# A change to a kernel

A Trainium2 kernel in Tile for eight cores. Each change is traced through the code before it is run; then its result is given, and at the end why.

## The inputs

From the reference program:

~~~python
D_MODEL = 1024
BATCH = 1
SEQ = 256
DEPTH = 1
BLOCK = 128
A_GROUPS = 4
A_GROUP_DIM = 128
A_WIDTH = A_GROUPS * A_GROUP_DIM
B_HEADS = 4
B_QK_DIM = 64
B_V_DIM = 2 * B_QK_DIM
B_QK_WIDTH = B_HEADS * 2 * B_QK_DIM
B_WIDTH = B_HEADS * B_V_DIM
C_HEADS = 8
C_HEAD_DIM = 64
C_WIDTH = C_HEADS * C_HEAD_DIM
N_BRANCHES = 3
GATE_WIDTH = N_BRANCHES * D_MODEL
IN_SPLITS = (A_WIDTH, A_WIDTH, B_QK_WIDTH, B_QK_WIDTH, B_WIDTH, C_WIDTH, C_WIDTH, C_WIDTH, GATE_WIDTH)
IN_WIDTH = 2 * A_WIDTH + 2 * B_QK_WIDTH + B_WIDTH + 3 * C_WIDTH + GATE_WIDTH
N_EXPERTS = 16
N_GROUPS = 4
EXPERTS_PER_GROUP = N_EXPERTS // N_GROUPS
TOP_K = 2
D_FF_EXPERT = 512
EPS = 1e-6
kernel_name = "hybrid_gated_gmlp_diffattn_stickbreak_groupmoe"
_drawn_inputs = setup_float32
def setup_float32(seed: int = 0) -> dict:
    key = jax.random.key(0)
    ks = jax.random.split(key, 20)
    f32 = jnp.float32
    resid = (2 * DEPTH) ** -0.5
    nrm = lambda k, shape, s: jax.random.normal(k, shape, dtype=f32) * s
    return {
        "x": nrm(ks[0], (BATCH, SEQ, D_MODEL), 1.0),
        "norm_mix_gain": 1.0 + nrm(ks[1], (DEPTH, D_MODEL), 0.02),
        "w_in": nrm(ks[2], (DEPTH, D_MODEL, IN_WIDTH), D_MODEL ** -0.5),
        "gmlp_w_s": nrm(ks[3], (DEPTH, A_GROUPS, BLOCK, BLOCK), BLOCK ** -0.5),
        "gmlp_b_s": 1.0 + nrm(ks[4], (DEPTH, A_GROUPS, BLOCK), 0.02),
        "gmlp_v_gain": 1.0 + nrm(ks[5], (DEPTH, A_WIDTH), 0.02),
        "diff_lambda": nrm(ks[6], (DEPTH, 4, B_QK_DIM), 0.1),
        "diff_subln_gain": 1.0 + nrm(ks[7], (DEPTH, B_V_DIM), 0.02),
        "w_up_a": nrm(ks[8], (DEPTH, A_WIDTH, D_MODEL), A_WIDTH ** -0.5),
        "w_up_b": nrm(ks[9], (DEPTH, B_WIDTH, D_MODEL), B_WIDTH ** -0.5),
        "w_up_c": nrm(ks[10], (DEPTH, C_WIDTH, D_MODEL), C_WIDTH ** -0.5),
        "w_out": nrm(ks[11], (DEPTH, D_MODEL, D_MODEL), D_MODEL ** -0.5 * resid),
        "norm_ffn_gain": 1.0 + nrm(ks[12], (DEPTH, D_MODEL), 0.02),
        "router_w": nrm(ks[13], (D_MODEL, N_EXPERTS), D_MODEL ** -0.5),
        "router_bias": nrm(ks[14], (N_EXPERTS,), 0.01),
        "moe_w1": nrm(ks[15], (DEPTH, N_EXPERTS, D_MODEL, D_FF_EXPERT), D_MODEL ** -0.5),
        "moe_w3": nrm(ks[16], (DEPTH, N_EXPERTS, D_MODEL, D_FF_EXPERT), D_MODEL ** -0.5),
        "moe_w2": nrm(ks[17], (DEPTH, N_EXPERTS, D_FF_EXPERT, D_MODEL), D_FF_EXPERT ** -0.5 * resid),
        "final_gain": 1.0 + nrm(ks[18], (D_MODEL,), 0.02),
    }
def setup_float32(seed=0):
    import zlib
    import numpy as np
    out = dict(_drawn_inputs(seed))
    spreads = {}
    factors = {'norm_mix_gain': 2.781,
     'gmlp_b_s': 19.294,
     'gmlp_v_gain': 27.903,
     'final_gain': 24.51,
     'diff_lambda': 5.671,
     'diff_subln_gain': 64.0,
     'norm_ffn_gain': 8.0,
     'router_bias': 4.012}
    for name, (base, spread) in spreads.items():
        noise = np.random.default_rng([zlib.crc32(name.encode()), seed]).standard_normal(out[name].shape)
        drawn = base * np.exp(spread * noise) if base else spread * noise
        out[name] = __import__('jax').numpy.asarray(drawn.astype(out[name].dtype))
    for name, factor in factors.items():
        out[name] = (out[name] * factor).astype(out[name].dtype)
    return out
def setup_inputs():
    return {k: jnp.asarray(v).astype(jnp.bfloat16) for k, v in setup_float32(0).items()}
~~~

## The kernel

This version passes the check below. Parts that the changes do not touch are left out, as marked.

~~~python
import math
import ml_dtypes
import numpy as np
import concourse.bass as bass
from concourse import mybir
BF = mybir.dt.bfloat16
F32 = mybir.dt.float32
I32 = mybir.dt.int32
AF = mybir.ActivationFunctionType
OP = mybir.AluOpType
AX = mybir.AxisListType
GRP = [list(range(8))]
ALL = ("core_a", "core_b", "hbm")
PAIR = ("core_a", "core_b")
NEG = -1.0e30
EPS = 1e-6
LAMBDA_INIT = 0.2
DEPTH = 3
WARM0 = 8
NG = (6, 4, 0)
def input_shard_spec():
    return {
        "gmlp_w_s": (None, PAIR, None, None),
        "gmlp_b_s": (None, PAIR, None),
        "gmlp_v_gain": (None, ALL),
        "w_up_a": (None, None, ALL),
        "w_up_b": (None, None, ALL),
        "w_up_c": (None, None, ALL),
        "w_out": (None, None, ALL),
        "router_w": (ALL, None),
        "moe_w1": (None, PAIR, None, "hbm"),
        "moe_w3": (None, PAIR, None, "hbm"),
        "moe_w2": (None, PAIR, "hbm", None),
    }
def _tables():
    bf = ml_dtypes.bfloat16
    i = np.arange(128)
    lt = (i[:, None] < i[None, :]).astype(np.float32)
    sel = np.zeros((128, 64), np.float32)
    for j in range(2):
        sel[i, 32 * j + 16 * j + i % 16] = 1.0
    shared_bf = np.concatenate(
        [
            np.eye(128),
            lt,
            np.ones((128, 128)),
            np.where(lt > 0, 0.0, NEG),
            (i[:, None] <= i[None, :]).astype(np.float32),
            sel,
            -1000.0 * np.eye(128),
        ],
        axis=1,
    ).astype(bf)
    neg4 = np.where(np.arange(4)[None, :] < np.arange(4)[:, None], -1e-20, 0.0).reshape(1, 16)
    shared_f = np.concatenate(
        [
            np.eye(128),
            -(i[:, None] >= i[None, :]).astype(np.float32),
            -np.ones((128, 128)),
            np.broadcast_to(i[None, :] - 1000.0, (128, 128)),
            np.broadcast_to(neg4, (128, 16)),
            (i[:, None] % 32 == i[None, :] % 32).astype(np.float32),
        ],
        axis=1,
    ).astype(np.float32)
    bias = np.zeros((8, 128, 256), np.float32)
    own = np.zeros((8, 128, 64), np.float32)
    thr = np.zeros((8, 128, 4), np.float32)
    for c in range(8):
        slope = 2.0 ** (-2.0 * (c // 2 + 1))
        q = (c % 2) * 128 + i[:, None]
        k = np.arange(256)[None, :]
        bias[c] = np.where(k <= q, -slope * (q - k), NEG)
        t = np.arange(32)
        own[c, 32 * (c % 4) + t, 32 * (c // 4) + t] = 1.0
        thr[c, :, : c // 2] = -1e-20
    mine = np.concatenate([bias, own, thr], axis=2).astype(bf)
    return shared_bf, shared_f, mine.reshape(8 * 128, -1)
def kernel(tc, ins, outs):
    nc = tc.nc
    out = outs[0]
    V, S, G, T = nc.vector, nc.scalar, nc.gpsimd, nc.tensor
    tb_bf, tb_f, tb_mine = _tables()
    d_bf = nc.inline_tensor(tb_bf, name="tbl_bf")
    d_f = nc.inline_tensor(tb_f, name="tbl_f")
    d_mine = nc.inline_tensor(tb_mine, name="tbl_mine")
    NM = tb_mine.shape[1]
# ... lines 88 to 91 left out
    half_t = nc.tensor.partition_id() % 2
    grp_g = nc.gpsimd.partition_id() // 2
    from contextlib import ExitStack
    with ExitStack() as es:
# ... lines 96 to 98 left out
        def bank(shape, name, dt=F32):
            return psb.tile(shape, dt, name=name, tag="bank")
        def st(shape, name, dt=F32, tag=None):
            if tag is None:
                return sb.tile(shape, dt, name=name)
            return sb.tile(shape, dt, name=name, tag=tag)
# ... lines 105 to 108 left out
        idt = st([128, 128], "idt", BF)
        idb = idt[:]
        prm1 = st([8, 128], "prm1", BF)
        rg = st([1, 4], "rg", BF)
        nc.sync.dma_start(idb, d_bf[:, 0:128])
        nc.scalar.dma_start(prm1[:], ins["norm_mix_gain"][0].rearrange("(k p) -> k p", p=128))
        nc.sync.dma_start(x_sb[:, 0, :], xin[:, 0, :])
        nc.scalar.dma_start(x_sb[:, 1, :], xin[:, 1, :])
        w_in = ins["w_in"][0].rearrange("(k p) n -> p k n", p=128)
        def load_in(dst, off):
            n = dst.shape[-1]
            nc.sync.dma_start(dst, w_in[:, :, bass.ds(off, n)])
# ... lines 121 to 127 left out
        load_in(w_cqk[:, :, 0:64], 2560 + pid * 64)
        load_in(w_cqk[:, :, 64:128], 3072 + pid * 64)
        load_in(w_bq[:], 1024 + hd * 128)
        load_in(w_v[:, :, 64:192], 2048 + hd * 128)
        load_in(w_v[:, :, 0:64], 512 + pid * 64)
        load_in(w_v[:, :, 192:256], 3584 + pid * 64)
        load_in(w_v[:, :, 256:320], pid * 64)
        mine = st([128, NM], "mine", BF)
        nc.sync.dma_start(mine[:], d_mine[bass.ds(pid * 128, 128), :])
        ssva = st([128, 8, 2], "ssva")
        cm0 = tc.collective(replica_groups=GRP, shared_outs=[ssva[:]], sems=1)
        c0c = cm0.__enter__()
        cbf = st([128, 832], "cbf", BF)
        nc.gpsimd.dma_start(cbf[:, 128:832], d_bf[:, 128:832])
        ltb, oneb, maskc, leb = (cbf[:, k * 128 : (k + 1) * 128] for k in range(1, 5))
        selb = [cbf[:, 640:672], cbf[:, 672:704]]
        nidb = cbf[:, 704:832]
        prm = st([32, 128], "prm", BF)
        V.memset(prm[:], 0.0)
        ws_sb = st([128, 128], "ws_sb", BF)
        nc.gpsimd.dma_start(ws_sb[:], ins["gmlp_w_s"][0, 0])
        nc.gpsimd.dma_start(prm[8:16, :], ins["norm_ffn_gain"][0].rearrange("(k p) -> k p", p=128))
        nc.gpsimd.dma_start(prm[16:17, :], ins["diff_subln_gain"][:, :])
        nc.gpsimd.dma_start(prm[19:20, :], ins["gmlp_b_s"][0])
        vg = st([128, 64], "vg", BF)
        nc.gpsimd.dma_start(vg[:], ins["gmlp_v_gain"][:, :].broadcast_to([128, 64]))
        lam_sb = st([128, 256], "lam_sb", BF)
        nc.gpsimd.dma_start(lam_sb[:], ins["diff_lambda"][:, :, :].rearrange("a b c -> a (b c)").broadcast_to([128, 256]))
        nc.sync.dma_start(prm[17:18, :], ins["norm_ffn_gain"][:, bass.ds(pid * 128, 128)])
        for b in range(3):
# ... lines 158 to 160 left out
        SYNC = mybir.DependencyInfo(mybir.DependencyClass.Sync, mybir.DependencyReason.DATA)
        def bg(dst, src, after=None):
            d = nc.sync.dma_start(dst, src)
            if after is not None:
                tc.add_manual_dep(d.ins, after.ins.name, SYNC, reason="leave the queues to the exchange")
            if len(chain) >= depth[0]:
                tc.add_manual_dep(d.ins, chain[-depth[0]].ins.name, SYNC, reason="few weight loads in flight")
            chain.append(d)
# ... lines 169 to 177 left out
        rb = st([128, 16], "rb", BF)
        nc.sync.dma_start(rb[:], ins["router_bias"][:].unsqueeze(0).broadcast_to([128, 16]))
        w_ac = st([128, 8, 128], "w_ac", BF)
        bg(w_ac[0:64], ins["w_up_a"][0].rearrange("(r p) n -> p r n", p=64))
# ... lines 182 to 199 left out
        for c in range(4):
            moe.append((fg[32 * c : 32 * c + 32, :], ins["final_gain"][256 * c : 256 * c + 256].unsqueeze(0).broadcast_to([32, 256])))
        moe_it = iter(moe)
        def load_moe(n, after=None):
            for _ in range(n):
                p = next(moe_it, None)
                if p is not None:
                    bg(p[0], p[1], after)
                    after = None
        load_moe(NG[0])
        epsc = st([128, 1], "epsc")
        V.memset(epsc[:], EPS)
# ... lines 212 to 219 left out
        def rsqrt(dst, src_ms, n):
            G.tensor_tensor(dst, src_ms, nhalf[:, 0:n], op=OP.pow)
        def keep_warm(n, cols=512, after=None):
            if n:
                wp = bank([128, 512], "wp")
                for i in range(n):
                    m = T.matmul(wp[:, 0:cols], wz[:, 0:128], wz[:, 0:cols], start=True, stop=True)
                    if i == 0 and after is not None:
                        tc.add_manual_dep(m.ins, after.ins.name, mybir.DependencyInfo(mybir.DependencyClass.Sync, mybir.DependencyReason.DATA), reason="keep the array's clock up")
# ... lines 229 to 241 left out
        S.activation(warm[:], epsc[:], AF.Exp)
        S.activation(junk[:], x_sb[:, 0, :], AF.Square, accum_out=ssx[:, 0:1])
        V.scalar_tensor_tensor(junkx[:], x_sb[:, 1, :], 1.0, x_sb[:, 1, :], OP.mult, OP.mult, accum_out=ssx[:, 1:2])
        xh = st([128, 8, 256], "xh", BF)
        xl = st([128, 8, 256], "xl", BF)
        xps = [bank([128, 2, 256], f"xp{q}", BF) for q in range(4)]
        for j in range(2):
            for k in range(8):
                T.transpose(xps[k // 2][:, k % 2, j * 128 : (j + 1) * 128], x_sb[:, j, k * 128 : (k + 1) * 128], idb)
        p_bk = bank([128, 256], "p_bk")
        p_c = bank([128, 256], "p_c")
        p_bq = bank([128, 128], "p_bq")
        korder = (0, 2, 1, 3, 4, 6, 5, 7)
        def bq_mm(n):
            k = korder[n]
            for h, xx in enumerate((xh, xl)):
                T.matmul(p_bq[:], w_bq[:, k], xx[:, k, bass.ds(half_t * 128, 128)], start=(h == 0 and n == 0), stop=(h == 1 and n == 7))
        def c_mm(n):
            k = korder[n]
            for h, xx in enumerate((xh, xl)):
                T.matmul(p_c[:], w_cqk[:, k], xx[:, k], start=(h == 0 and n == 0), stop=(h == 1 and n == 7))
        LAG = 3
        for n, k in enumerate(korder):
            S.activation(xh[:, k], xps[k // 2][:, k % 2], AF.Copy, scale=gmix[:, k : k + 1])
            V.scalar_tensor_tensor(xl[:, k], xps[k // 2][:, k % 2], gmix[:, k : k + 1], xh[:, k], OP.mult, OP.subtract)
            for h, xx in enumerate((xh, xl)):
# ... lines 268 to 270 left out
        msx = st([128, 2], "msx")
        G.tensor_scalar(msx[:], ssx[:], 1.0 / 1024, EPS, OP.mult, OP.add)
        rsx = st([128, 2], "rsx")
        rsqrt(rsx[:], msx[:], 2)
# ... lines 275 to 277 left out
        rbp = bank([128, 256], "rbp")
        T.matmul(rbp[:], onef[:], dgx[:].rearrange("p j t -> p (j t)"), start=True, stop=True)
        rB = st([128, 256], "rB")
        S.copy(rB[:], rbp[:])
        for n in range(8 - LAG, 8):
            c_mm(n)
# ... lines 284 to 287 left out
        def proj_T(ps, w, ks=range(8)):
            for k in ks:
                for h, xx in enumerate((xh, xl)):
                    m = T.matmul(ps, w[:, k], xx[:, k], start=(h == 0 and k == 0), stop=(h == 1 and k == 7))
            return m
        rq = st([128, 128], "rq")
        V.tensor_scalar(rq[:], rB[:, bass.ds(half_v * 128, 128)], 0.125, None, OP.mult)
        bk = st([128, 256], "bk")
        bq = st([128, 128], "bq")
        V.tensor_tensor(bq[:], p_bq[:], rq[:], op=OP.mult)
        V.tensor_tensor(bk[:], p_bk[:], rB[:], op=OP.mult)
        rB8 = st([64, 256], "rB8")
        G.tensor_scalar(rB8[:], rB[0:64], 0.125, None, OP.mult)
        ntri = st([128, 128], "ntri")
        G.tensor_scalar(ntri[:], ltb, -1.0, None, OP.add)
        G.tensor_copy(regw[:, 1:2], wz[0:1, bass.ds(grp_g, 1)])
        HG = [st([128, 4, 128], f"HG{f}", BF) for f in range(2)]
        for f in range(2):
            G.memset(HG[f][:], 0.0)
        y1 = [st([128, 2, 256], f"y1{c}", BF) for c in range(4)]
        for c in range(4):
            G.memset(y1[c][:], 0.0)
        p_v = [bank([128, 192], f"p_v{j}") for j in range(2)]
        def v_mm(j, ps, cs):
            for k in range(8):
                for h, xx in enumerate((xh, xl)):
                    T.matmul(ps, xx[:, k, j * 128 : (j + 1) * 128], w_v[:, k, cs], start=(h == 0 and k == 0), stop=(h == 1 and k == 7))
        va = st([128, 2, 64], "va")
        ug = st([128, 2, 64], "ug")
        vb = st([128, 2, 128], "vb")
        vc = st([128, 2, 64], "vc")
        ssv = st([128, 2], "ssv")
        junk2 = st([128, 64], "junk2")
        v_mm(0, p_v[0][:], slice(0, 192))
        sbp = [bank([128, 256], "sbp0"), bank([128, 256], "sbp1")]
        for m in range(2):
            T.matmul(sbp[m][:], bq[64 * m : 64 * m + 64, :], bk[64 * m : 64 * m + 64, :], start=True, stop=False)
        for m in range(2):
            T.matmul(sbp[m][:], idb, mine[:, 0:256], start=False, stop=True)
        wsp = bank([128, 128], "wsp", BF)
        T.transpose(wsp[:], ws_sb[:], idb)
        pp = bank([128, 32], "pp", BF)
        T.transpose(pp[:], prm[:], idb[0:32, 0:32])
        lss = st([128, 2], "lss")
        for m in range(2):
            V.scalar_tensor_tensor(junk2[:], lam_sb[:, m * 128 : m * 128 + 64], 1.0, lam_sb[:, m * 128 + 64 : m * 128 + 128], OP.mult, OP.mult, accum_out=lss[:, m : m + 1])
        cq = st([64, 256], "cq")
        ck = st([64, 256], "ck")
# ... lines 336 to 343 left out
        for m in range(2):
            V.reduce_max(nmx[:, m : m + 1], sbp[m][:], axis=AX.X, negate=True)
            S.activation(eb[m][:], sbp[m][:], AF.Exp, bias=nmx[:, m : m + 1], accum_out=ssm[:, m : m + 1])
        v_mm(1, p_v[1][:], slice(0, 192))
        p_w = bank([128, 2, 128], "p_w")
        v_mm(0, p_w[:, 0], slice(192, 320))
        S.activation(warm[:], epsc[:], AF.Gelu_apprx_tanh)
        nlam = st([128, 1], "nlam")
        V.scalar_tensor_tensor(nlam[:], lex[:, 1:2], -LAMBDA_INIT, lex[:, 0:1], OP.add, OP.subtract)
        rsm = st([128, 2], "rsm")
        V.reciprocal(rsm[:], ssm[:])
# ... lines 355 to 358 left out
        ab = st([128, 256], "ab")
        V.scalar_tensor_tensor(ab[:], eb[0][:], rsm[:, 0:1], e1s[:], OP.mult, OP.add)
        abp = bank([128, 2, 128], "abp")
        for kt in range(2):
# ... lines 363 to 372 left out
        for j in range(2):
            S.activation(va[:, j], p_v[j][:, 0:64], AF.Gelu_apprx_tanh, scale=rsx[:, j : j + 1])
        for j in range(2):
            V.scalar_tensor_tensor(junk2[:], va[:, j], 1.0, va[:, j], OP.mult, OP.mult, accum_out=ssv[:, j : j + 1])
# ... lines 377 to 413 left out
        def gate_mm(b, ks=range(8)):
            if len(p_g) <= b:
                p_g.append(bank([128, 256], f"p_g{b}"))
            return proj_T(p_g[b][:], w_g[b], ks)
        def gate_ev(b):
            V.tensor_tensor(gf[:, b], p_g[b][:], rB[:], op=OP.mult)
        zc = bank([128, 384], "zc")
        MK = dict(stop=True, skip_group_check=True)
# ... lines 422 to 452 left out
        ybp = bank([128, 128], "ybp")
        T.matmul(ybp[:], ob[:], dgo[:], start=True, stop=True)
        tA = st([128, 2, 256], "tAC", BF)
        tB = st([128, 2, 128], "tB", BF)
        S.copy(tA[0:64, 0], yap[:])
        V.tensor_tensor(tA[0:64, 1], yap[:], tA[0:64, 0], op=OP.subtract)
        incA = c1c.remote_dma_broadcast_einops(yA[0:64], tA[0:64], remote_sem=sA, repeat="R p h f -> S p R h f")
        S.activation(tB[:, 0], ybp[:], AF.Copy, scale=gsub[:, 0:1])
        V.scalar_tensor_tensor(tB[:, 1], ybp[:], gsub[:, 0:1], tB[:, 0], OP.mult, OP.subtract)
        incB = c1c.remote_dma_broadcast_einops(yB[:], tB[:], remote_sem=sB, repeat="R p h f -> S p R h f")
        ycp = bank([128, 256], "ycp")
        T.matmul(ycp[64:128, 0:128], vc[:, 0], ac[:, 0:128], start=True, stop=True)
        T.matmul(ycp[64:128, 128:256], vc[:, 0], ac[:, 128:256], start=True, stop=False)
        T.matmul(ycp[64:128, 128:256], vc[:, 1], ac[:, 256:384], start=False, stop=True)
        S.copy(tA[64:128, 0], ycp[64:128])
        V.tensor_tensor(tA[64:128, 1], ycp[64:128], tA[64:128, 0], op=OP.subtract)
        incC = c1c.remote_dma_broadcast_einops(yA[64:128], tA[64:128], remote_sem=sC, repeat="R p h f -> S p R h f")
# ... lines 470 to 474 left out
        gate_mm(1)
        load_moe(NG[1], gate_mm(2, range(0, 4)))
        gate_mm(2, range(4, 8))
        hp = [bank([128, 128], f"hp{j}") for j in range(2)]
        for j in range(2):
            T.matmul(hp[j][:], x_own[:, j], idb, start=True, stop=False)
        for b in range(3):
            gate_ev(b)
            S.activation(tg[:, b], gf[:, b], AF.Tanh, scale=0.5)
            G.tensor_scalar(tg[:, b], tg[:, b], 0.5, 0.5, OP.mult, OP.add)
        rwg = st([128, 16], "rwg")
        V.tensor_scalar(rwg[:], rw[:], pt[:, 17:18], 16.0, OP.mult, OP.mult)
        rb05 = st([128, 16], "rb05")
        V.tensor_scalar(rb05[:], rb[:], 0.5, None, OP.add)
        yM = [[st([128, 8, 128], f"yM{j}{h}", BF) for h in range(2)] for j in range(2)]
        tM = [[st([128, 128], f"tM{j}{h}", BF) for h in range(2)] for j in range(2)]
# ... lines 491 to 493 left out
        for j in range(2):
# ... lines 495 to 501 left out
            for r in range(8):
                for h in range(2):
                    st_, sp_ = (r == 0 and h == 0), (r == 7 and h == 1)
                    T.matmul(pA[:], w_ac[0:64, r], yA[0:64, r, h, ts_], start=st_, stop=sp_)
                    T.matmul(pC[:], w_ac[64:128, r], yA[64:128, r, h, ts_], start=st_, stop=sp_)
            mB = st([128, 128], f"mB{j}")
            mA = st([128, 128], f"mA{j}")
            mC = st([128, 128], f"mC{j}")
            V.tensor_tensor(mB[:], tg[:, 1, ts_], pB[:], op=OP.mult)
            V.tensor_tensor(mA[:], tg[:, 0, ts_], pA[:], op=OP.mult)
            sAB = st([128, 128], f"sAB{j}")
            sm = st([128, 128], f"sm{j}")
            G.tensor_tensor(sAB[:], mA[:], mB[:], op=OP.add)
            V.tensor_tensor(mC[:], tg[:, 2, ts_], pC[:], op=OP.mult)
            V.tensor_tensor(tM[j][0][:], sAB[:], mC[:], op=OP.add)
            G.tensor_tensor(sm[:], sAB[:], mC[:], op=OP.add)
            V.tensor_tensor(tM[j][1][:], sm[:], tM[j][0][:], op=OP.subtract)
            for h in range(2):
                inc2.append(c2c.remote_dma_broadcast_einops(yM[j][h][:], tM[j][h][:], remote_sem=c2c.sems[2 * j + h], repeat="R p f -> S p R f"))
        keep_warm(3)
        for m in range(4):
            c2c.wait_inc(c2c.sems[m], inc2[m], acquire=[yM[m // 2][m % 2][:]])
        cm2.__exit__(None, None, None)
        hT = st([128, 256], "hT")
        hsq = st([128, 128], "hsq")
        tR = st([128, 2, 17], "tR")
        tH = [st([128, 128], f"tH{j}", BF) for j in range(2)]
        yR = st([128, 9, 2, 17], "yR")
# ... lines 530 to 536 left out
        for j in range(2):
            ts_ = slice(j * 128, (j + 1) * 128)
            for h in range(2):
                for r in range(8):
                    T.matmul(hp[j][:], w_o[:, r], yM[j][h][:, r], start=False, stop=(r == 7 and h == 1))
            V.tensor_copy(hT[:, ts_], hp[j][:])
        for j in range(2):
            ts_ = slice(j * 128, (j + 1) * 128)
            T.transpose(htp[j][:], hT[:, ts_], idf)
            T.matmul(rp[j][:], hT[:, ts_], rwg[:], start=True, stop=True)
            S.activation(hsq[:], htp[j][:], AF.Square, accum_out=tR[:, j, 16:17])
            V.tensor_copy(tR[:, j, 0:16], rp[j][:])
        S.copy(tH[0][:], htp[0][:])
        keep_warm(5)
        keep_warm(38, 32)
        incR = c3c.remote_dma_broadcast_einops(yR[:, 0:8], tR[:], remote_sem=sR, repeat="R p j f -> S p R j f")
        S.copy(tH[1][:], htp[1][:])
        incH = [c3c.remote_dma_broadcast_einops(yH[j][:], tH[j][:], remote_sem=(sH0, sH1)[j], repeat="R p f -> S p R f") for j in range(2)]
        c3c.wait_inc(sR, incR, acquire=[yR[:, 0:8]])
        for j in range(2):
            c3c.wait_inc((sH0, sH1)[j], incH[j], acquire=[yH[j][:]])
        cm3.__exit__(None, None, None)
        LS = st([128, 2], "LS")
        V.reduce_sum(LS[:], yR[:, :, :, 16].rearrange("p r j -> p j r"), axis=AX.X)
        rsh = st([128, 2], "rsh")
        rsqrt(rsh[:], LS[:], 2)
        L = st([128, 2, 16], "L")
        gi = V.reduce_sum(L[:], yR[:, 0:8, :, 0:16].rearrange("p r j f -> p j f r"), axis=AX.X)
        depth[0] = 5
        load_moe(99, gi)
        keep_warm(6, after=gi)
        th = st([128, 2, 16], "th")
        for j in range(2):
            S.activation(th[:, j], L[:, j], AF.Tanh, scale=rsh[:, j : j + 1])
        sel = st([128, 2, 16], "sel")
        gi = V.scalar_tensor_tensor(sel[:], th[:], 0.5, rb05[:].unsqueeze(1).broadcast_to([128, 2, 16]), OP.mult, OP.add)
        lh = st([128, 2, 16], "lh")
        for j in range(2):
            G.tensor_scalar(lh[:, j], L[:, j], rsh[:, j : j + 1], -40.0, OP.mult, OP.max)
        ee = st([128, 2, 16], "ee")
        S.activation(ee[:], lh[:], AF.Exp, scale=-2.0)
        S.activation(warm[:], epsc[:], AF.Silu)
        s8 = sel[:].rearrange("p j (g e) -> p (j g) e", e=4)
        ps6 = st([128, 8, 6], "ps6")
        G.tensor_tensor(ps6[:, :, 3:5], s8[:, :, 0:2], s8[:, :, 2:4], op=OP.add)
        V.tensor_tensor(ps6[:, :, 0:3], s8[:, :, 0:3], s8[:, :, 1:4], op=OP.add)
        V.tensor_tensor(ps6[:, :, 5:6], s8[:, :, 0:1], s8[:, :, 3:4], op=OP.add)
        gs = st([128, 2, 4], "gs")
        V.reduce_max(gs[:].rearrange("p j g -> p (j g)"), ps6[:], axis=AX.X)
        nb = st([128, 2], "nb")
        jk4 = st([128, 2, 4], "jk4")
        for j in range(2):
            V.scalar_tensor_tensor(jk4[:, j], gs[:, j], gs[:, j, bass.ds(grp_v, 1)], mine[:, 320:324], OP.subtract, OP.is_gt, accum_out=nb[:, j : j + 1])
        gm = st([128, 2], "gm", BF)
        V.tensor_scalar(gm[:], nb[:], 0.5, None, OP.is_lt)
        posp = bank([128, 3], "posp")
        for j in range(2):
            T.matmul(posp[:, j : j + 1], ltb, gm[:, j : j + 1], start=True, stop=False)
            T.matmul(posp[:, j : j + 1], nidb, gm[:, j : j + 1], start=False, stop=j == 0)
        T.matmul(posp[:, 1:2], oneb, gm[:, 0:1], start=False, stop=True)
        T.matmul(posp[:, 2:3], oneb, gm[:, 0:1], start=True, stop=False)
        T.matmul(posp[:, 2:3], oneb, gm[:, 1:2], start=False, stop=True)
        keep_warm(2)
        posm = st([128, 3], "posm")
        V.tensor_copy(posm[:], posp[:])
        cnt = st([128, 1], "cnt", I32)
        gown = st([128, 2, 4], "gown", BF)
        def own_gates():
            aff = st([128, 2, 16], "aff")
            dn = st([128, 2, 16], "dn")
            G.tensor_scalar(dn[:], ee[:], 1.0, None, OP.add)
            V.reciprocal(aff[:], dn[:])
            so = st([128, 2, 4], "so")
            G.tensor_copy(so[:], sel[:, :, bass.ds(grp_g * 4, 4)])
            ao = st([128, 2, 4], "ao")
            G.tensor_copy(ao[:], aff[:, :, bass.ds(grp_g * 4, 4)])
            D = st([128, 2, 4, 4], "D")
            V.tensor_tensor(D[:], so[:].unsqueeze(2).broadcast_to([128, 2, 4, 4]), so[:].unsqueeze(3).broadcast_to([128, 2, 4, 4]), op=OP.subtract)
            C = st([128, 2, 16], "C")
            V.tensor_tensor(C[:], D[:].rearrange("p a b c -> p a (b c)"), neg4.unsqueeze(1).broadcast_to([128, 2, 16]), op=OP.is_gt)
            rank = st([128, 8], "rank")
            V.reduce_sum(rank[:], C[:].rearrange("p a (b c) -> p (a b) c", c=4), axis=AX.X)
            wa = st([128, 2, 4], "wa")
            V.scalar_tensor_tensor(wa[:].rearrange("p j e -> p (j e)"), rank[:], 1.5, ao[:].rearrange("p j e -> p (j e)"), OP.is_lt, OP.mult)
            den = st([128, 2], "den")
            V.reduce_sum(den[:], wa[:], axis=AX.X)
            V.tensor_scalar(den[:], den[:], 1e-37, None, OP.max)
            rden = st([128, 2], "rden")
            V.reciprocal(rden[:], den[:])
            for j in range(2):
                V.tensor_scalar(gown[:, j], wa[:, j], rden[:, j : j + 1], None, OP.mult)
        def positions(ps_):
            pos = posm
            if ps_:
                pos = st([128, 2], "pos1")
                V.tensor_scalar(pos[:], posm[:, 0:2], -128.0, None, OP.add)
            P = st([128, 2, 128], f"P{ps_}", BF)
            Pr = st([128, 2, 128], f"Pr{ps_}", BF)
            for j in range(2):
                V.tensor_scalar(Pr[:, j], iota, pos[:, j : j + 1], rsh[:, j : j + 1], OP.is_equal, OP.mult)
            for j in range(2):
                V.tensor_scalar(P[:, j], iota, pos[:, j : j + 1], None, OP.is_equal)
            return P, Pr
        def gather(ps_, Pr, banks=None):
            xg = st([128, 8, 128], f"xg{ps_}", BF)
            for q in range(4):
                xgp = banks[q][:, 0:256].rearrange("p (i t) -> p i t", i=2) if banks else bank([128, 2, 128], "xgp")[:]
                for i in range(2):
                    for j in range(2):
                        T.matmul(xgp[:, i], yH[j][:, 2 * q + i], Pr[:, j], start=j == 0, stop=j == 1)
                if q % 2 == 0:
                    V.tensor_tensor(xg[:, 2 * q : 2 * q + 2], xgp, gffn[:, 2 * q : 2 * q + 2].unsqueeze(2).broadcast_to([128, 2, 128]), op=OP.mult)
                else:
                    for i in range(2):
                        k = 2 * q + i
                        S.activation(xg[:, k], xgp[:, i], AF.Copy, scale=gffn[:, k : k + 1])
            return xg
        def transposed(ps_, P, ptp=None):
            PT = st([128, 2, 128], f"PT{ps_}", BF)
            ptp = ptp or bank([128, 2, 128], "ptp", BF)
            for j in range(2):
                T.transpose(ptp[:, j], P[:, j], idb)
            V.tensor_copy(
                PT[:].rearrange("p j (S i) -> p S j i", S=8),
                ptp[:].rearrange("p h (S j i) -> p (h S) j i", j=2, i=16),
            )
            return PT
        gb = st([128, 4, 128], "gb", BF)
        NB = 96
        NX = 128 - NB
        def pair_mm(ps, p, ks):
            for k in ks:
                for i in range(2):
                    T.matmul(ps[64 * i : 64 * i + 64, :], xg0[:, k, 0:64], w13[:, 2 * p + i, k], start=k == 0, stop=k == 7)
        def quad_mm(ps, ks):
            for k in ks:
                for e in range(4):
                    T.matmul(ps[32 * e : 32 * e + 32, :], xg0[:, k, 64:96], w13[:, e, k], start=k == 0, stop=k == 7)
        def act(ps, i):
            sg = st([128, 256], f"sg{i}")
            S.activation(sg[:], ps[:, 0:256], AF.Silu)
            hg = st([128, 256], f"hg{i}", BF)
            V.scalar_tensor_tensor(hg[:], ps[:, 256:512], gxs0[:, i : i + 1], sg[:], OP.mult, OP.mult)
            return hg
        def to_HG(hg, tb, es, sl):
            ne = es.stop - es.start
            for f in range(2):
                T.transpose(tb[f][:], hg[:, f * 128 : (f + 1) * 128], idb)
            V.tensor_copy(HG[0][:, es, sl], tb[0][:].rearrange("p (e s) -> p e s", e=ne))
            S.copy(HG[1][:, es, sl], tb[1][:].rearrange("p (e s) -> p e s", e=ne))
        def more_slots(xg, P):
            fb = [bank([128, 512], f"fb{i}") for i in range(4)]
            tbk = [bank([128, 2, 128], f"tb{i}", BF) for i in range(2)]
            ex, gx = fb[0], fb[1][:, 0:1]
            for k in range(8):
                for e in range(4):
                    T.matmul(ex[NX * e : NX * e + NX, :], xg[:, k, NB:128], w13[:, e, k], start=k == 0, stop=k == 7)
            for e in range(4):
                for j in range(2):
                    T.matmul(gx[NX * e : NX * e + NX, :], P[:, j, NB:128], gown[:, j, e : e + 1], start=j == 0, stop=j == 1)
            gxs = st([128, 1], "gxs")
            V.tensor_copy(gxs[:], gx)
            sx = st([128, 256], "sx")
            S.activation(sx[:], ex[:, 0:256], AF.Silu)
            hx = st([128, 256], "hx", BF)
            V.scalar_tensor_tensor(hx[:], ex[:, 256:512], gxs[:, 0:1], sx[:], OP.mult, OP.mult)
            for f in range(2):
                T.transpose(tbk[0][:, f], hx[:, f * 128 : (f + 1) * 128], idb)
            for f in range(2):
                V.tensor_copy(HG[f][:, :, NB:128], tbk[0][:, f].rearrange("p (e s) -> p e s", e=4))
            return fb, tbk
        def next_slots(fb, tbk):
# ... lines 709 to 711 left out
            for j in range(2):
                T.matmul(gsp, P[:, j], gown[:, j], start=j == 0, stop=j == 1)
            gsl = st([128, 4], "gsl")
            V.tensor_copy(gsl[:], gsp)
            PT = transposed(1, P, tbk[0])
            hx = []
            for e in range(4):
# ... lines 719 to 726 left out
                for f in range(2):
                    T.transpose(htr[:, f], h[:, f * 128 : (f + 1) * 128], idb)
                hT_ = st([128, 2, 128], f"hyT{e}", BF)
                S.copy(hT_[:], htr[:])
                hx.append(hT_)
            yx = st([128, 1024], "yx", BF)
            for q in range(2):
                ygx = fb[q]
                for e in range(4):
                    for f in range(2):
                        T.matmul(ygx[:], hx[e][:, f], w2[:, e, f, q * 512 : (q + 1) * 512], start=(e == 0 and f == 0), stop=(e == 3 and f == 1))
                S.copy(yx[:, q * 512 : (q + 1) * 512], ygx[:])
                for j in range(2):
                    yp = fb[2 + j][:].rearrange("p (c f) -> p c f", c=2)
                    T.matmul(yp, PT[:, j], yx[:, q * 512 : (q + 1) * 512], start=True, stop=True)
                    for c in range(2):
                        V.tensor_copy(y1[2 * q + c][:, j], yp[:, c])
        P0, Pr0 = positions(0)
        V.tensor_copy(cnt[:], posp[:, 2:3])
        xg0 = gather(0, Pr0)
        own_gates()
        ET = mybir.EngineType
        gxs0 = st([128, 3], "gxs0")
        pp0 = bank([128, 512], "pp0")
        px = bank([128, 512], "px")
        gxp = bank([128, 3], "gxp")
        tb0 = [bank([128, 128], f"tb0{f}", BF) for f in range(2)]
        tbx = [bank([128, 128], f"tbx{f}", BF) for f in range(2)]
        pair_mm(pp0, 0, range(8))
        quad_mm(px, range(0, 2))
        for i in range(3):
            w = 32 if i == 2 else 64
            for q in range(128 // w):
                for j in range(2):
                    e = q if i == 2 else 2 * i + q
                    T.matmul(gxp[w * q : w * q + w, i : i + 1], P0[:, j, 64:96] if i == 2 else P0[:, j, 0:64], gown[:, j, e : e + 1], start=j == 0, stop=j == 1)
        V.tensor_copy(gxs0[:], gxp[:])
        hg0 = act(pp0, 0)
        PT0 = transposed(0, P0)
        pp1_ = bank([128, 512], "pp1_")
        n_own = nc.values_load(cnt[0:1, 0:1], engines=[ET.PE, ET.Activation, ET.DVE], min_val=0, max_val=256)
        quad_mm(px, range(2, 8))
        hgx = act(px, 2)
        pair_mm(pp1_, 1, range(0, 4))
        to_HG(hg0, tb0, slice(0, 2), slice(0, 64))
        to_HG(hgx, tbx, slice(0, 4), slice(64, 96))
        pair_mm(pp1_, 1, range(4, 8))
        with tc.If(n_own > NB):
            fb_, tb_ = more_slots(xg0, P0)
            with tc.If(n_own > 128):
                next_slots(fb_, tb_)
        hg1 = act(pp1_, 1)
        S.activation(warm[:], epsc[:], AF.Sqrt)
        z = [st([128, 2, 256], f"z{c}", BF) for c in range(4)]
        y = [st([128, 2, 256], f"y{c}", BF) for c in range(4)]
        yg = [st([128, 256], f"yg{c}", BF) for c in range(4)]
        def down(c, es=range(4), ygp=None):
            ygp = ygp or bank([128, 256], "ygp")
            for e in es:
                for f in range(2):
                    T.matmul(ygp[:], HG[f][:, e], w2[:, e, f, c * 256 : (c + 1) * 256], start=(e == 0 and f == 0), stop=(e == 3 and f == 1))
            return ygp
        def scatter(c):
            yp = [bank([128, 256], f"yp{j}") for j in range(2)]
            T.matmul(yp[1][:], idb, y1[c][:, 1], start=True, stop=False)
            T.matmul(yp[0][:], PT0[:, 0], yg[c][:], start=True, stop=True)
            T.matmul(yp[1][:], PT0[:, 1], yg[c][:], start=False, stop=True)
            V.tensor_tensor(y[c][:, 0], y1[c][:, 0], yp[0][:], op=OP.add)
            S.copy(y[c][:, 1], yp[1][:])
            inc4.append(c4c.remote_dma_broadcast_einops(z[c][:], y[c][:], remote_sem=c4c.sems[c], rearrange="R (S p) j f -> S (R p) j f", sizes={"S": 8}))
        cm4 = tc.collective(replica_groups=GRP, shared_outs=[t[:] for t in z], sems=4)
        c4c = cm4.__enter__()
        inc4 = []
        tb1 = [bank([128, 128], f"tb1{f}", BF) for f in range(2)]
        ygp = [down(c, (0, 1)) for c in range(2)]
        to_HG(hg1, tb1, slice(2, 4), slice(0, 64))
        ygp += [down(c, (0, 1)) for c in range(2, 4)]
        down(0, (2, 3), ygp[0])
        V.tensor_copy(yg[0][:], ygp[0][:])
        down(1, (2, 3), ygp[1])
        S.copy(yg[1][:], ygp[1][:])
        down(2, (2, 3), ygp[2])
        V.tensor_copy(yg[2][:], ygp[2][:])
        scatter(0)
        down(3, (2, 3), ygp[3])
        S.copy(yg[3][:], ygp[3][:])
        for c in range(1, 4):
            scatter(c)
        for c in range(4):
# ... lines 816 to 822 left out
        for c in range(4):
            for j in range(2):
                T.matmul(fin[c][32 * c : 32 * c + 32, :], own[j], yH[j][:, 2 * c : 2 * c + 2, :], start=j == 0, stop=False)
        for c in range(4):
            hs = slice(32 * c, 32 * c + 32)
            for j in range(2):
                T.matmul(fin[c][hs, :], selb[j], z[c][:, j], start=False, stop=j == 1)
            S.activation(sqf[hs], fin[c][hs], AF.Square, accum_out=ssf[hs])
            V.tensor_tensor(fz[hs], fin[c][hs], fg[hs], op=OP.mult)
        ssp = bank([128, 1], "ssp")
        T.matmul(ssp[:], blk, ssf[:], start=True, stop=True)
        sd = st([128, 1], "sd")
        S.activation(sd[:], ssp[:], AF.Sqrt, scale=1.0 / 1024, bias=epsc[:])
        fo = st([128, 256], "fo", BF)
        rsf = st([128, 1], "rsf")
        V.reciprocal(rsf[:], sd[:])
        V.tensor_scalar(fo[:, 0:160], fz[:, 0:160], rsf[:, 0:1], None, OP.mult)
        S.activation(fo[:, 160:256], fz[:, 160:256], AF.Copy, scale=rsf[:, 0:1])
        o = st([128, 8, 256], "o", BF)
        ov = out[0].rearrange("(r t) d -> t r d", t=32)
# ... lines 843 to 849 left out
~~~

## The check

Each version is built for the chip and then run in the instruction-level simulator with its race detector on. The run must end, and the outputs must be finite and agree with the reference within bounds. A version can fail by a data race, a semaphore race, a deadlock, NaN or inf, wrong values, a read of memory that it has not written, or a refusal by the build. The simulator fills memory that was never written with NaN and refuses most reads of bytes that still belong to an earlier tile. Tile gives a tile its slot at its first write; tiles of one tag take their slots in the order in which the code first writes them, while other ready work may be reordered; a deadlock over slots is found when the kernel is built.

## Change 1, to the kernel above

~~~diff
--- before.py
+++ after.py
@@ -17,7 +17,7 @@
 LAMBDA_INIT = 0.2
 DEPTH = 3
 WARM0 = 8
-NG = (6, 4, 0)
+NG = (5, 4, 0)
 def input_shard_spec():
     return {
         "gmlp_w_s": (None, PAIR, None, None),
@@ -48,6 +48,7 @@
             (i[:, None] <= i[None, :]).astype(np.float32),
             sel,
             -1000.0 * np.eye(128),
+            np.stack([np.arange(4)[None, :] == (i // 64 + 2 * p)[:, None] for p in range(2)] + [np.arange(4)[None, :] == (i // 32)[:, None]], 1).reshape(128, 12),
         ],
         axis=1,
     ).astype(bf)
@@ -137,11 +138,12 @@
         ssva = st([128, 8, 2], "ssva")
         cm0 = tc.collective(replica_groups=GRP, shared_outs=[ssva[:]], sems=1)
         c0c = cm0.__enter__()
-        cbf = st([128, 832], "cbf", BF)
-        nc.gpsimd.dma_start(cbf[:, 128:832], d_bf[:, 128:832])
+        cbf = st([128, 844], "cbf", BF)
+        nc.gpsimd.dma_start(cbf[:, 128:844], d_bf[:, 128:844])
         ltb, oneb, maskc, leb = (cbf[:, k * 128 : (k + 1) * 128] for k in range(1, 5))
         selb = [cbf[:, 640:672], cbf[:, 672:704]]
         nidb = cbf[:, 704:832]
+        emask = cbf[:, 832:844].rearrange("p (i e) -> p i e", e=4)
         prm = st([32, 128], "prm", BF)
         V.memset(prm[:], 0.0)
         ws_sb = st([128, 128], "ws_sb", BF)
@@ -304,9 +306,9 @@
         HG = [st([128, 4, 128], f"HG{f}", BF) for f in range(2)]
         for f in range(2):
             G.memset(HG[f][:], 0.0)
-        y1 = [st([128, 2, 256], f"y1{c}", BF) for c in range(4)]
-        for c in range(4):
-            G.memset(y1[c][:], 0.0)
+        y1 = [st([128, 4, 256], f"y1{j}", BF) for j in range(2)]
+        for j in range(2):
+            G.memset(y1[j][:], 0.0)
         p_v = [bank([128, 192], f"p_v{j}") for j in range(2)]
         def v_mm(j, ps, cs):
             for k in range(8):
@@ -511,10 +513,10 @@
             V.tensor_tensor(mA[:], tg[:, 0, ts_], pA[:], op=OP.mult)
             sAB = st([128, 128], f"sAB{j}")
             sm = st([128, 128], f"sm{j}")
-            G.tensor_tensor(sAB[:], mA[:], mB[:], op=OP.add)
             V.tensor_tensor(mC[:], tg[:, 2, ts_], pC[:], op=OP.mult)
+            V.tensor_tensor(sAB[:], mA[:], mB[:], op=OP.add)
             V.tensor_tensor(tM[j][0][:], sAB[:], mC[:], op=OP.add)
-            G.tensor_tensor(sm[:], sAB[:], mC[:], op=OP.add)
+            V.tensor_tensor(sm[:], sAB[:], mC[:], op=OP.add)
             V.tensor_tensor(tM[j][1][:], sm[:], tM[j][0][:], op=OP.subtract)
             for h in range(2):
                 inc2.append(c2c.remote_dma_broadcast_einops(yM[j][h][:], tM[j][h][:], remote_sem=c2c.sems[2 * j + h], repeat="R p f -> S p R f"))
@@ -566,13 +568,13 @@
         load_moe(99, gi)
         keep_warm(6, after=gi)
         th = st([128, 2, 16], "th")
-        for j in range(2):
-            S.activation(th[:, j], L[:, j], AF.Tanh, scale=rsh[:, j : j + 1])
+        ls = st([128, 2, 16], "ls")
+        V.tensor_tensor(ls[:], L[:], rsh[:].unsqueeze(2).broadcast_to([128, 2, 16]), op=OP.mult)
+        S.activation(th[:], ls[:], AF.Tanh)
         sel = st([128, 2, 16], "sel")
         gi = V.scalar_tensor_tensor(sel[:], th[:], 0.5, rb05[:].unsqueeze(1).broadcast_to([128, 2, 16]), OP.mult, OP.add)
         lh = st([128, 2, 16], "lh")
-        for j in range(2):
-            G.tensor_scalar(lh[:, j], L[:, j], rsh[:, j : j + 1], -40.0, OP.mult, OP.max)
+        G.tensor_scalar(lh[:], ls[:], -40.0, None, OP.max)
         ee = st([128, 2, 16], "ee")
         S.activation(ee[:], lh[:], AF.Exp, scale=-2.0)
         S.activation(warm[:], epsc[:], AF.Silu)
@@ -598,7 +600,6 @@
         T.matmul(posp[:, 2:3], oneb, gm[:, 1:2], start=False, stop=True)
         keep_warm(2)
         posm = st([128, 3], "posm")
-        V.tensor_copy(posm[:], posp[:])
         cnt = st([128, 1], "cnt", I32)
         gown = st([128, 2, 4], "gown", BF)
         def own_gates():
@@ -626,7 +627,7 @@
             for j in range(2):
                 V.tensor_scalar(gown[:, j], wa[:, j], rden[:, j : j + 1], None, OP.mult)
         def positions(ps_):
-            pos = posm
+            pos = posp
             if ps_:
                 pos = st([128, 2], "pos1")
                 V.tensor_scalar(pos[:], posm[:, 0:2], -128.0, None, OP.add)
@@ -740,37 +741,42 @@
                     yp = fb[2 + j][:].rearrange("p (c f) -> p c f", c=2)
                     T.matmul(yp, PT[:, j], yx[:, q * 512 : (q + 1) * 512], start=True, stop=True)
                     for c in range(2):
-                        V.tensor_copy(y1[2 * q + c][:, j], yp[:, c])
+                        V.tensor_copy(y1[j][:, 2 * q + c], yp[:, c])
         P0, Pr0 = positions(0)
-        V.tensor_copy(cnt[:], posp[:, 2:3])
+        V.tensor_copy(posm[:], posp[:])
+        V.tensor_copy(cnt[:], posm[:, 2:3])
         xg0 = gather(0, Pr0)
         own_gates()
         ET = mybir.EngineType
         gxs0 = st([128, 3], "gxs0")
+        gxj = st([128, 3, 4], "gxj")
+        Pd = [st([128, 2, 128], f"Pd{i}", BF) for i in range(2)]
+        for i in range(2):
+            w = 64 // (i + 1)
+            G.tensor_copy(Pd[i][:].rearrange("p j (r s) -> p j r s", s=w), P0[:, :, 64 * i : 64 * i + w].unsqueeze(2).broadcast_to([128, 2, 128 // w, w]))
         pp0 = bank([128, 512], "pp0")
         px = bank([128, 512], "px")
-        gxp = bank([128, 3], "gxp")
+        gxp = bank([128, 2, 4], "gxp")
         tb0 = [bank([128, 128], f"tb0{f}", BF) for f in range(2)]
         tbx = [bank([128, 128], f"tbx{f}", BF) for f in range(2)]
         pair_mm(pp0, 0, range(8))
-        quad_mm(px, range(0, 2))
+        quad_mm(px, range(0, 8))
+        for i in range(2):
+            for j in range(2):
+                T.matmul(gxp[:, i], Pd[i][:, j], gown[:, j], start=j == 0, stop=j == 1)
+        PT0 = transposed(0, P0)
         for i in range(3):
-            w = 32 if i == 2 else 64
-            for q in range(128 // w):
-                for j in range(2):
-                    e = q if i == 2 else 2 * i + q
-                    T.matmul(gxp[w * q : w * q + w, i : i + 1], P0[:, j, 64:96] if i == 2 else P0[:, j, 0:64], gown[:, j, e : e + 1], start=j == 0, stop=j == 1)
-        V.tensor_copy(gxs0[:], gxp[:])
-        hg0 = act(pp0, 0)
-        PT0 = transposed(0, P0)
+            V.scalar_tensor_tensor(gxj[:, i], gxp[:, i // 2], 1.0, emask[:, i], OP.mult, OP.mult, accum_out=gxs0[:, i : i + 1])
+            if i == 0:
+                hg0 = act(pp0, 0)
         pp1_ = bank([128, 512], "pp1_")
         n_own = nc.values_load(cnt[0:1, 0:1], engines=[ET.PE, ET.Activation, ET.DVE], min_val=0, max_val=256)
-        quad_mm(px, range(2, 8))
+        quad_mm(px, range(8, 8))
         hgx = act(px, 2)
-        pair_mm(pp1_, 1, range(0, 4))
+        pair_mm(pp1_, 1, range(0, 6))
         to_HG(hg0, tb0, slice(0, 2), slice(0, 64))
         to_HG(hgx, tbx, slice(0, 4), slice(64, 96))
-        pair_mm(pp1_, 1, range(4, 8))
+        pair_mm(pp1_, 1, range(6, 8))
         with tc.If(n_own > NB):
             fb_, tb_ = more_slots(xg0, P0)
             with tc.If(n_own > 128):
@@ -787,20 +793,26 @@
                     T.matmul(ygp[:], HG[f][:, e], w2[:, e, f, c * 256 : (c + 1) * 256], start=(e == 0 and f == 0), stop=(e == 3 and f == 1))
             return ygp
         def scatter(c):
-            yp = [bank([128, 256], f"yp{j}") for j in range(2)]
-            T.matmul(yp[1][:], idb, y1[c][:, 1], start=True, stop=False)
-            T.matmul(yp[0][:], PT0[:, 0], yg[c][:], start=True, stop=True)
-            T.matmul(yp[1][:], PT0[:, 1], yg[c][:], start=False, stop=True)
-            V.tensor_tensor(y[c][:, 0], y1[c][:, 0], yp[0][:], op=OP.add)
-            S.copy(y[c][:, 1], yp[1][:])
+            yp0 = bank([128, 256], "yp0")
+            yp1 = ypa[c % 2][:, c // 2]
+            T.matmul(yp0[:], PT0[:, 0], yg[c][:], start=True, stop=True)
+            T.matmul(yp1, PT0[:, 1], yg[c][:], start=False, stop=c >= 2, skip_group_check=True)
+            V.tensor_tensor(y[c][:, 0], y1[0][:, c], yp0[:], op=OP.add)
+            S.copy(y[c][:, 1], yp1)
             inc4.append(c4c.remote_dma_broadcast_einops(z[c][:], y[c][:], remote_sem=c4c.sems[c], rearrange="R (S p) j f -> S (R p) j f", sizes={"S": 8}))
         cm4 = tc.collective(replica_groups=GRP, shared_outs=[t[:] for t in z], sems=4)
         c4c = cm4.__enter__()
         inc4 = []
         tb1 = [bank([128, 128], f"tb1{f}", BF) for f in range(2)]
-        ygp = [down(c, (0, 1)) for c in range(2)]
+        ygp = [bank([128, 256], "ygp") for c in range(4)]
+        ypa = [bank([128, 2, 256], f"ypa{i}") for i in range(2)]
+        for i in range(2):
+            T.matmul(ypa[i][:], idb, y1[1][:, i::2], start=True, stop=False, skip_group_check=True)
+        for c in range(2):
+            down(c, (0, 1), ygp[c])
         to_HG(hg1, tb1, slice(2, 4), slice(0, 64))
-        ygp += [down(c, (0, 1)) for c in range(2, 4)]
+        for c in range(2, 4):
+            down(c, (0, 1), ygp[c])
         down(0, (2, 3), ygp[0])
         V.tensor_copy(yg[0][:], ygp[0][:])
         down(1, (2, 3), ygp[1])
~~~

### Trace

1. Hunks in the diff's order.
 - `NG` goes from (6, 4, 0) to (5, 4, 0): fewer expert loads go to the sync queue in the first batch.
 - `_tables`: 12 more columns in `shared_bf`.
 - `cbf` widens to 844 columns; new view `emask` [128,3,4].
 - `y1`: four tiles [128,2,256] become two tiles [128,4,256], indexed by token half first.
 - `sAB` and `sm` move from GpSimd to Vector.
 - `ls` added; `th` and `lh` computed from it.
 - The early `posm` copy is removed; `positions(0)` reads `posp` in PSUM; `posm` is written after it, and `cnt` is taken from `posm`.
 - `next_slots`: the `y1` index is swapped.
 - Gate gathering: new `gxj`, `Pd`; `gxp` becomes [128,2,4]; three masked reductions fill `gxs0`; `PT0` and the matmul splits are reordered.
 - `scatter`: one `yp0` bank per call and shared `ypa` banks preloaded from `y1[1]`; the four `ygp` tiles are declared up front.

2. `NG`. `load_moe(5)` takes five items and `load_moe(NG[1], gate_mm(2, range(0, 4)))` four; later `load_moe(99, gi)` drains the iterator. Is any item skipped? `moe_it` is one iterator, so every item is still loaded once. Could an item be read before its load in program order? The item list is partly left out. The printed item `fg` and the printed expert weights `w13` and `w2` are used after the last call. In `bg` each dependency points to an earlier entry of `chain` or to an earlier instruction, so none points forward.

3. Table width: five 128-column blocks make 640, `sel` 704, the -1000 identity 832, plus 12 = 844. `np.stack(..., 1)` of three [128,4] arrays gives [128,3,4], reshaped to 12 columns with i outer and e inner. `rearrange("p (i e) -> p i e", e=4)` undoes exactly that. The DMA `cbf[:, 128:844]` covers 832:844, so `emask` has a writer. The old slices end at 832 and are unmoved. The masks 0 and 1 are exact in bf16.

4. `y1`. Both tiles are memset whole: 2 x 4 x 256, the same bytes as before. The old `y1[2q+c][:, j]` becomes `y1[j][:, 2q+c]`, and in the readers `y1[c][:, 0]` becomes `y1[0][:, c]`. For half 1, `y1[1][:, i::2]` takes rows 0,2 for i=0 and 1,3 for i=1, while `ypa[c % 2][:, c // 2]` gives c=0 to bank 0 row 0, c=2 to bank 0 row 1, c=1 and c=3 to bank 1 rows 0 and 1. The mapping agrees. The write inside the `If` precedes both readers in program order.

5. `sAB`/`sm` on Vector. Operands `mA`, `mB`, `mC` are SBUF fp32 at the same partitions. `sAB` is now written after `mC` and before its first reader, `tM[j][0]`; `sm` comes before `tM[j][1]`. Vector-to-Vector read-after-write needs a semaphore by the Trainium skill's page on VectorE; these are tracked tiles, so the waits are generated. The arithmetic is unchanged.

6. `ls`. `L` [128,2,16] times `rsh` [128,2] broadcast over the last axis gives the same product that `scale=rsh` and the old `OP.mult` gave. `lh = max(ls, -40)` is the same value as before, and the removed per-j loops leave no unwritten half, since both halves are covered by the whole-tile forms. All operands are SBUF, legal for GpSimd too.

7. `posp` as pointer scalar. `V.tensor_scalar(Pr[:, j], iota, pos[:, j : j + 1], rsh[:, j : j + 1], ...)` now takes one scalar from PSUM and one from SBUF. Is that legal? Both are fp32, which meets the shared-dtype rule. PSUM reads by VectorE are allowed for any dtype, and the Trainium skill's PSUM page says that pointer scalars do not count towards the one-PSUM-input limit. `iota` comes from SBUF anyway. Columns 0 and 1 of `posp` have finished groups: column 1 ends with `oneb`, `stop=True`. `posm` is then copied before the only other user, `positions(1)` inside the `If`, and before `cnt`. The converted count is the same number. `posp` keeps its bank slightly longer, until the `posm` copy, which waits only on Vector work already ahead of it.

8. `Pd`. For i=0, w=64: `P0[:, :, 0:64]` repeated twice into [128,2,2,64]. For i=1, w=32: `P0[:, :, 64:96]` repeated four times into [128,2,4,32]. Both fill 128 columns. Source and destination are SBUF, which GpSimd may use; three free dimensions fit a four-dimension pattern.

9. `gxp[:, i]` = `Pd[i][:, j]`.T @ `gown[:, j]`: 128 rows by 4 experts, summed over j. Row p of i=0 holds the gates of slot p mod 64, and of i=1 slot 64 + p mod 32. Does the second `start=True` damage group 0 in the bank? Group 0 has both its matmuls issued before, and clearing bits leaves data. In the reductions, i=0 and i=1 read `gxp[:, 0]` and i=2 reads `gxp[:, 1]` (`i // 2` = 0, 0, 1). The masks select expert p//64, p//64+2 and p//32: the experts written by `pair_mm` 0, `pair_mm` 1 and `quad_mm`. One nonzero term per sum gives the old gate. One PSUM tensor input each; the accumulator is fp32.

10. Readiness of `gxs0`: `act(pp0, 0)` follows i=0; `act(px, 2)` follows the loop; `act(pp1_, 1)` is later still. `quad_mm(px, range(0, 8))` issues k 0 to 7 once, and `range(8, 8)` is empty; `pair_mm(pp1_, ...)` covers 0..5 and 6..7. No k is lost or doubled.

11. Banks before the `If`, by first write: `pp0`, `px`, `gxp`, `ptp`, `pp1_`, `tb0` x2, `tbx` x2 = 9. Does the ninth block? `pp0` is freed by `act(pp0, 0)`, which the `tb0` transposes already need, and `ptp` by the `PT0` copy. Neither waits on `tbx`. Inside the `If`: `pp1_` plus `fb` 4 and `tbk` 2 = 7 of 8.

12. Banks after: `ypa` 2, `ygp` 0 and 1, `tb1` 2, `ygp` 2 and 3 make exactly 8. `pp1_` must be gone by then; it is read by `hg1`, which precedes the `tb1` transposes. The ninth, `yp0` of `scatter(0)`, comes after both `tb1` readers in `to_HG` and after `yg[0]` has drained `ygp[0]`; neither reader needs `yp0`. The next `yp0` tiles find `ygp[1]` and later banks free. The lines that create `fin` are left out; `ypa` is released by the `S.copy` calls, which wait on nothing of `fin`.

13. Accumulation in `ypa`. The preload covers [128,2,256] = 512 fp32, one full 2 KiB bank, with `start=True`, so every bit is set. All four scatter matmuls use `start=False` on disjoint columns and add. `S.copy` reads row 0 while the group is open; the skill's PSUM page allows a synchronised mid-group read, and `skip_group_check=True` is passed. Could the c=2 matmul collide with the c=0 copy in that bank? They are one tile, and same-bank accesses by two engines within a tensor are serialized.

14. Forecast. No fault survives the steps. The riskiest new access is the mid-group read of `ypa` by `S.copy` while its other half awaits a matmul; it is closed by the whole-bank preload with `skip_group_check=True` and same-tile ordering. The remaining doubt is builder acceptance of the PSUM pointer scalar and the stepped slice `i::2`. The version should pass.

Verdict before the run: it passes the check (chance of passing: 84 in 100).

### Result

The version passed the check.

## Why change 1 passed

A near version was refused by the build:

~~~text
AssertionError: matmul: the stationary operand (lhsT) lowers to [[256, 128], [0, 2], [1, 64]], which must be a [K, M] pattern with exactly one free dimension (got 3 dims including the partition dim); slice or rearrange lhsT so its free dims merge (the compiler back end: "RHS AP can only have one free dimension")
~~~

From that version to this one (the hunks that bear on the fault; 6 others are left out):

~~~diff
--- before.py
+++ after.py
@@ -745,5 +744,6 @@
                         V.tensor_copy(y1[j][:, 2 * q + c], yp[:, c])
         P0, Pr0 = positions(0)
-        V.tensor_copy(cnt[:], posp[:, 2:3])
+        V.tensor_copy(posm[:], posp[:])
+        V.tensor_copy(cnt[:], posm[:, 2:3])
         xg0 = gather(0, Pr0)
         own_gates()
@@ -751,4 +751,8 @@
         gxs0 = st([128, 3], "gxs0")
         gxj = st([128, 3, 4], "gxj")
+        Pd = [st([128, 2, 128], f"Pd{i}", BF) for i in range(2)]
+        for i in range(2):
+            w = 64 // (i + 1)
+            G.tensor_copy(Pd[i][:].rearrange("p j (r s) -> p j r s", s=w), P0[:, :, 64 * i : 64 * i + w].unsqueeze(2).broadcast_to([128, 2, 128 // w, w]))
         pp0 = bank([128, 512], "pp0")
         px = bank([128, 512], "px")
@@ -760,6 +764,5 @@
         for i in range(2):
             for j in range(2):
-                sl = P0[:, j, 64 * i : 64 * i + 64 // (i + 1)].unsqueeze(1).broadcast_to([128, 2 * i + 2, 64 // (i + 1)])
-                T.matmul(gxp[:, i], sl, gown[:, j], start=j == 0, stop=j == 1)
+                T.matmul(gxp[:, i], Pd[i][:, j], gown[:, j], start=j == 0, stop=j == 1)
         PT0 = transposed(0, P0)
         for i in range(3):
@@ -771,8 +774,8 @@
         quad_mm(px, range(8, 8))
         hgx = act(px, 2)
-        pair_mm(pp1_, 1, range(0, 5))
+        pair_mm(pp1_, 1, range(0, 6))
         to_HG(hg0, tb0, slice(0, 2), slice(0, 64))
         to_HG(hgx, tbx, slice(0, 4), slice(64, 96))
-        pair_mm(pp1_, 1, range(5, 8))
+        pair_mm(pp1_, 1, range(6, 8))
         with tc.If(n_own > NB):
             fb_, tb_ = more_slots(xg0, P0)
~~~

The place most likely to break was the stationary operand of the new gate matmuls. They need the 64 (or 32) slot columns of `P0` repeated across 128 output rows. The near version passed the repetition to the matmul as a broadcast view, `P0[:, j, 64 * i : ...].unsqueeze(1).broadcast_to([128, 2 * i + 2, ...])`. For i=0 that lowers to `[[256, 128], [0, 2], [1, 64]]`: a partition step, a step-0 repeat of 2 and a run of 64. The repeat and the run cannot merge, and the builder demands a [K, M] pattern with one free dimension. The rule comes from the message.

This version writes the repetition into SBUF first, with `G.tensor_copy(Pd[i][:]...)`, and gives the matmul `Pd[i][:, j]`, 128 contiguous columns. The broadcast is now the source of an elementwise copy, which the build accepted.

The other risk is the two shared `ypa` banks. In each, the full 512-column preload with `start=True` sets every bit, and the two later `start=False` matmuls add on disjoint columns. The near version's refusal says nothing about the other lines that differ.

On a chip. No chip run of this version is shown, and a pass in the simulator leaves that open.

The trace in hindsight. The forecast was right. Step 9 checked the sum and masks of the `Pd` matmul but never asked how many free dimensions its stationary operand has, the point on which the near version fell; step 8 counted dimensions only for the copy. One statement is false, without effect on the forecast: step 7 says that `posp` keeps its bank slightly longer. Before the change its last reader, `V.tensor_copy(cnt[:], posp[:, 2:3])`, already stood right after `positions(0)`, where the `posm` copy now stands, so by the code's order the last read has not moved. The pass settles step 14's doubts: the PSUM pointer scalar and `i::2` were accepted. Steps 2 and 12 leaned partly on left-out lines, the expert list and `fin`.

To carry over. When a change replaces per-slice matmuls by one matmul over repeated columns, check that the stationary operand lowers to one free dimension; in that operand a step-0 repeat beside a run does not merge, so copy it out first, as here, or keep the per-slice matmuls.
